# A change to a kernel

A Trainium2 kernel in Tile. Each change is traced through the code before it is run; then its result is given, and at the end why.

## The inputs

From the reference program:

~~~python
D_MODEL = 1024
BATCH = 1
SEQ = 256
DEPTH = 2
HEAD_DIM = 64
N_SB_HEADS = 12
SB_WIDTH = N_SB_HEADS * HEAD_DIM
N_MEM_HEADS = 4
MEM_WIDTH = N_MEM_HEADS * HEAD_DIM
MEM_TOKENS = 256
MIX_WIDTH = SB_WIDTH + MEM_WIDTH
POOL_WINDOWS = (2, 4, 8, 16)
N_POOL_GROUPS = len(POOL_WINDOWS)
POOL_WIDTH = SB_WIDTH
POOL_GROUP = POOL_WIDTH // N_POOL_GROUPS
D_FF = -(-8 * D_MODEL // (3 * 256)) * 256
SB_BLOCK = 128
N_A_LAYERS = DEPTH // 2
N_B_LAYERS = DEPTH - N_A_LAYERS
EPS = 1e-6
DEPTH_2 = 1
N_HEADS_A = 8
N_IDX_HEADS = 8
IDX_DIM = 32
TOPK_TOKENS = 256
N_HEADS_B = 8
N_KV_GROUPS_B = 2
HEADS_PER_GROUP = N_HEADS_B // N_KV_GROUPS_B
CMP_BLOCK = 32
CMP_STRIDE = 16
CMP_HIDDEN = 128
SLC_BLOCK = 64
N_SLC_BLOCKS = 16
WINDOW = 512
FORCED_SCORE = 1.0e4
N_BUCKETS = 32
MAX_DISTANCE = 128
D_FF_2 = 4 * D_MODEL
Q_BLOCK_A = 128
Q_BLOCK_B = 64
W_QA = N_HEADS_A * HEAD_DIM
W_KA = HEAD_DIM
W_VA = HEAD_DIM
W_QI = N_IDX_HEADS * IDX_DIM
W_KI = IDX_DIM
W_WI = N_IDX_HEADS
def setup_inputs(seed=0):
    out = dict(first_inputs(seed))
    for name, value in second_inputs(seed + 1).items():
        if name != "x":
            out[name + "_2"] = value
    return out
def setup_inputs(seed=0):
    import zlib
    import numpy as np
    out = dict(_drawn_inputs(seed))
    spreads = {}
    factors = {'mem_norm': 8.0,
     'kv_norm': 2.841,
     'b_norm_mix': 4.897,
     'norm_mix_2': 3.283,
     'cmp_pe_k_2': 8.0,
     'cmp_pe_v_2': 3.078,
     'norm_mlp_2': 3.141,
     'norm_final_2': 2.727}
    for name, (base, spread) in spreads.items():
        noise = np.random.default_rng([zlib.crc32(name.encode()), seed]).standard_normal(out[name].shape)
        drawn = base * np.exp(spread * noise) if base else spread * noise
        out[name] = __import__('jax').numpy.asarray(drawn.astype(out[name].dtype))
    for name, factor in factors.items():
        out[name] = (out[name] * factor).astype(out[name].dtype)
    return out
~~~

## The kernel

This version passes the check below. Parts that the changes do not touch are left out, as marked.

~~~python
import math
from collections import deque
import numpy as np
import concourse.bass as bass
import concourse.tile as tile
from concourse import mybir
F = mybir.dt.float32
R = mybir.dt.float32r
BF = mybir.dt.bfloat16
ACT = mybir.ActivationFunctionType
OP = mybir.AluOpType
AX = mybir.AxisListType
D = 1024
S = 256
NCH = 8
UNIT = 1024
RAW_BUFS = 6
SPLIT_BUFS = 6
AHEAD = 4
NEG = -1.0e30
TAKEN = -3.0e38
POOL_WINDOWS = (2, 4, 8, 16)
D_FF = 2816
D_FF_2 = 4096
OUT_ORDER = (6, 7, 0, 1, 2, 3, 4, 5)
IN2 = dict(q_a=0, k_a=512, v_a=576, q_i=640, k_i=896, w_i=928, q_b=936, kv_b=1448, g_b=2216, gates=2240)
GAINS = ("a_norm_mix", "mem_norm", "a_norm_ffn", "kv_norm", "b_norm_mix", "b_norm_ffn",
         "final_norm", "norm_mix_2", "norm_mlp_2")
def rows_block(w, ks, cols, kc=128):
    return [w[k * kc:(k + 1) * kc][:, cols] for k in ks]
def plan():
    units = []
    def add(name, pieces):
        n = sum(sum(c1 - c0 for c0, c1 in cs) for _, _, _, cs in pieces)
        assert n <= UNIT, (name, n)
        units.append((name, n, pieces))
    def wide(name, arr, cols, per):
        for i in range(NCH // per):
            add(f"{name}{i}", [(arr, (i * per + k) * 128, 128, cols) for k in range(per)])
    def tall(name, arr, cols):
        add(name, [(arr, k * 128, 128, cols) for k in range(NCH)])
    def deep(name, arr, rows):
        for k in rows:
            add(f"{name}{k}", [(arr, k * 128, 128, [(0, 1024)])])
    def ffn(p, up, down, width, gated):
        lag = 2 if gated else 4
        n = width // 128
        wide(f"{p}_up", up, [(0, 256), (width, width + 256)] if gated else [(0, 512)], 2)
        for c in range(lag, n):
            tall(f"{p}_g{c}", up, [(128 * c, 128 * c + 128)])
            if gated:
                tall(f"{p}_u{c}", up, [(width + 128 * c, width + 128 * c + 128)])
            deep(f"{p}_dn", down, [c - lag])
        deep(f"{p}_dn", down, range(n - lag, n))
# ... lines 55 to 94 left out
    for g in (2, 3, 0, 1):
        wide(f"c_g{g}_", "w_in_2", [(o["gates"] + 512 * g, o["gates"] + 512 * g + 512)], 2)
    for x in "ba":
        for h in range(2):
# ... lines 99 to 104 left out
def group_tiles():
    tiles = []
    for j in range(6):
        for i in range(8):
            g = i // 2
            if 192 * g < 128 * j + 128 and 192 * g + 192 > 128 * j:
                tiles.append((j, i))
    return tiles
class Kernel:
    def __init__(self, tc, ins, out, units):
        self.tc, self.nc, self.ins, self.out = tc, tc.nc, ins, out
        self.units = units
        self.pos = {u[0]: i for i, u in enumerate(units)}
        nc = self.nc
        self.V, self.A, self.G, self.T = nc.vector, nc.scalar, nc.gpsimd, nc.tensor
        self.now = self.hold = 0
        self.later = []
        self.pieces = deque()
        self.next_load = self.next_split = self.next_get = 0
        self.raw, self.split = {}, {}
    def load(self):
        i = self.next_load
        if i >= len(self.units):
            return
        self.next_load += 1
        n = self.units[i][1]
        self.raw[i] = self.wpool.tile([128, UNIT], F, name="raw", bufs=RAW_BUFS)
        self.nc.sync.dma_start(out=self.raw[i][:, :n], in_=self.ins["weights"][i, :, :n])
    def queue_split(self):
        i = self.next_split
# ... lines 135 to 138 left out
        hi = self.wpool.tile([128, UNIT], R, name="whi", bufs=SPLIT_BUFS)
        lo = self.wpool.tile([128, UNIT], R, name="wlo", bufs=SPLIT_BUFS)
# ... lines 141 to 143 left out
            def p0(a=a, b=b):
                self.A.activation(out=hi[:, a:b], in_=self.raw[i][:, a:b], func=ACT.Copy)
            def p1(a=a, b=b):
                self.V.tensor_tensor(out=lo[:, a:b], in0=self.raw[i][:, a:b], in1=hi[:, a:b].bitcast(F),
                                     op=OP.subtract)
                if b == n:
                    del self.raw[i]
                    self.load()
            self.pieces.append((i, p0))
            self.pieces.append((i, p1))
    def get(self, name):
        i = self.next_get
        assert self.units[i][0] == name, (name, self.units[i][0])
        self.next_get += 1
        while self.next_split <= i:
            self.queue_split()
        while self.pieces and self.pieces[0][0] <= i:
            self.pieces.popleft()[1]()
        while self.next_split <= min(i + AHEAD, len(self.units) - 1):
            self.queue_split()
        return self.split.pop(i)
    def tick(self):
        self.now += 1
        if self.later:
            due = [f for t, f in self.later if t <= self.now]
            self.later = [(t, f) for t, f in self.later if t > self.now]
            for f in due:
                f()
        if self.pieces:
            ahead = self.pieces[0][0] - self.next_get
            if ahead < 2 or self.now >= self.hold and (self.now % 2 == 0 or len(self.pieces) > 2):
                self.pieces.popleft()[1]()
    def defer(self, n, f):
        self.later.append((self.now + n, f))
    def flush(self):
        while self.later:
            self.later.sort(key=lambda x: x[0])
            self.later.pop(0)[1]()
    def bank(self, name, bufs=None):
        if bufs is None:
            bufs = {"mm": 2, "tr": 2}.get(name, 1)
        return self.psum.tile([128, 512], F, name=name, bufs=bufs)
    def mm3(self, out, a, b, ahi, bhi, start, stop):
        T = self.T
        (a_hi, a_lo), (b_hi, b_lo) = a, b
        T.matmul(out, a_hi[ahi], b_hi[bhi], start=start, stop=False)
        T.matmul(out, a_hi[ahi], b_lo[bhi], start=False, stop=False)
        T.matmul(out, a_lo[ahi], b_hi[bhi], start=False, stop=stop)
    def split_into(self, hi, lo, src, gain=None):
        if gain is None:
            self.A.activation(out=hi, in_=src, func=ACT.Copy)
            self.V.tensor_tensor(out=lo, in0=src, in1=hi.bitcast(F), op=OP.subtract)
        else:
            self.A.activation(out=hi, in_=src, func=ACT.Copy, scale=gain)
            self.V.scalar_tensor_tensor(out=lo, in0=src, scalar=gain, in1=hi.bitcast(F),
                                        op0=OP.mult, op1=OP.subtract)
    def new_set(self, name, chunks=8):
        return (self.sets.tile([128, chunks, 256], R, name=name + "hi"),
                self.sets.tile([128, chunks, 256], R, name=name + "lo"))
    TURN_BANKS = {(0, 0): ("tr", "tr"), (1, 0): ("acc0", "acc1"), (0, 1): ("acc2", "acc3"), (1, 1): ("tr", "tr")}
    TURN_AFTER = {(0, 0): 2, (1, 0): 3, (0, 1): 6, (1, 1): 3}
# ... lines 205 to 218 left out
    def table(self, func):
        self.A.activation(out=self.scrap, in_=self.mhalf, func=func)
    def rms(self, src, t, out):
        ss = self.small.tile([128, 2], F, name="ss", bufs=4)
        junk = self.small.tile([128, D], F, name="junk", bufs=1)
        self.A.activation(out=junk, in_=src[t], func=ACT.Square, accum_out=ss[:, 0:1])
        self.V.tensor_scalar(out=ss[:, 1:2], in0=ss[:, 0:1], scalar1=1.0 / D, scalar2=1e-6, op0=OP.mult, op1=OP.add)
        self.G.tensor_tensor(out=out[:, t:t + 1], in0=ss[:, 1:2], in1=self.mhalf, op=OP.pow)
    def spread(self, r, name):
        b = self.bank("tr")
        for t in range(2):
            self.T.transpose(b[:, t * 128:(t + 1) * 128], r[:, t:t + 1].to_broadcast([128, 128]), self.ident)
        o = self.small.tile([128, 256], F, name=name, bufs=2)
        self.A.activation(out=o, in_=b[:, :256], func=ACT.Copy)
        return o
# ... lines 234 to 250 left out
    def proj_tall(self, name, xs, done, bank="mm"):
        w = self.get(name)
        b = self.bank(bank)
        for k in range(NCH):
            self.mm3(b[:, :256], w, xs, (slice(None), slice(k * 128, k * 128 + 128)),
                     (slice(None), k), k == 0, k == NCH - 1)
            if k == NCH - 1:
                done(b[:, :256])
            if k % 2:
                self.tick()
                yield
# ... lines 262 to 278 left out
    def accs(self):
        return [[self.bank(f"acc{2 * t + h}") for h in range(2)] for t in range(2)]
    def residual(self, sets, tail=None, scale=None, part=None, wait=(8, 5)):
        def done(t, h, ps):
# ... lines 283 to 291 left out
            if sets is not None:
                self.defer(self.TURN_AFTER[t, h], lambda: self.norm_T(self.x, t, h, sets))
            if h == 1 and tail is not None:
                self.defer(wait[t], lambda: tail(t))
        return done
    def ffn(self, p, n, xs, r, done, gated):
# ... lines 298 to 300 left out
        first = tuple(wk.tile([128, lag, 256], R, name=x) for x in ("first_hi", "first_lo"))
        def new(c):
            parts[c] = tuple(wk.tile([128, 256], R, name=x, bufs=lag + 1) for x in ("fhi", "flo"))
            return parts[c]
        def wide_done(t, ps):
            a = wk.tile([128, 512], F, name="fa", bufs=2)
            s = wk.tile([128, 512], F, name="fs", bufs=2)
# ... lines 308 to 313 left out
            def turn():
                b = self.bank("tr")
                for c in range(lag):
                    parts[c] = (first[0][:, c], first[1][:, c])
                    self.T.transpose(b[:, c * 128:c * 128 + 128], a[:, c * 128:c * 128 + 128], self.ident)
                sl = (slice(None), slice(None), slice(t * 128, t * 128 + 128))
                self.split_into(first[0][sl], first[1][sl],
                                b[:, :lag * 128].rearrange("p (c t) -> p c t", c=lag))
            self.defer(4, turn)
        def split(c, a):
            hi, lo = new(c)
            self.split_into(hi, lo, a)
        def gate_done(ps):
            s = parts["s"] = wk.tile([128, 256], F, name="gs", bufs=2)
            self.V.tensor_tensor(out=s, in0=ps, in1=self.rb_ffn, op=OP.mult)
            self.A.activation(out=s, in_=s, func=ACT.Silu)
        def up_done(c):
            def done(ps):
                s = parts["s"]
                self.V.tensor_tensor(out=s, in0=s, in1=ps, op=OP.mult)
                split(c, s)
            return done
        def square_done(c):
            def done(ps):
                s = wk.tile([128, 256], F, name="gs", bufs=2)
                self.A.activation(out=s, in_=ps, func=ACT.Relu)
                self.V.tensor_tensor(out=s, in0=s, in1=s, op=OP.mult)
                split(c, s)
            return done
        if gated:
            self.defer(10, lambda: setattr(self, "rb_ffn", self.spread(r, "rb")))
        yield from self.proj_wide(f"{p}_up", xs, 512, 2, wide_done)
        acc = None
# ... lines 347 to 371 left out
    def copy_out(self, out, src):
        self.flip = not getattr(self, "flip", False)
        if self.flip:
            self.V.tensor_copy(out=out, in_=src)
        else:
            self.A.activation(out=out, in_=src, func=ACT.Copy)
    def mem_attention(self, pool, qT, kT, v, o_bank, finish, zbanks):
        jobs = []
        st = {}
        sums = pool.tile([128, 2, 4], F, name="msum")
        def job(n, t, hh):
            def scores():
                z = st[n] = self.bank(zbanks[n % len(zbanks)])
                sl = slice(64 * hh, 64 * hh + 64)
                for j in range(2):
                    self.T.matmul(z[:, j * 256:j * 256 + 256], qT[sl, j, t * 128:t * 128 + 128], kT[sl, j, :],
                                  start=True, stop=True)
                return True
            def weights():
                z = st[n]
                mx = self.small.tile([128, 4], F, name="mx", bufs=4)
                self.V.tensor_reduce(out=mx[:, 0:2], in_=z.rearrange("p (j s) -> p j s", j=2), axis=AX.X, op=OP.max)
                self.V.tensor_scalar(out=mx[:, 2:4], in0=mx[:, 0:2], scalar1=-1.0, scalar2=None, op0=OP.mult)
                p = st[n] = pool.tile([128, 512], F, name="p", bufs=3)
                for j in range(2):
                    h = 2 * j + hh
                    self.A.activation(out=p[:, j * 256:j * 256 + 256], in_=z[:, j * 256:j * 256 + 256], func=ACT.Exp,
                                      bias=mx[:, 2 + j:3 + j], accum_out=sums[:, t, h:h + 1])
            def turn():
                b = self.bank("tr")
                for c in range(4):
                    self.T.transpose(b[:, c * 128:c * 128 + 128], st[n][:, c * 128:c * 128 + 128], self.ident)
                pt = st[n] = pool.tile([128, 512], F, name="pt", bufs=2)
                self.copy_out(pt, b)
            def mix():
# ... lines 407 to 412 left out
                if n == 3:
                    rec = pool.tile([128, 2, 4], F, name="mrec")
                    self.V.reciprocal(out=rec, in_=sums)
                    o = pool.tile([128, 2, 256], F, name="os", bufs=2)
# ... lines 417 to 426 left out
    def feature_major(self, o, dst, c0):
        b = self.bank("tr")
        for c in range(2):
            for t in range(2):
                self.T.transpose(b[:, c * 256 + t * 128:c * 256 + t * 128 + 128],
                                 o[:, t, c * 128:c * 128 + 128], self.ident)
        hi, lo = dst
        self.split_into(hi[:, c0:c0 + 2], lo[:, c0:c0 + 2], b.rearrange("p (c t) -> p c t", c=2))
    def head_scores(self, z, q, k, rows, j, extra=None):
        sl = slice(rows, rows + 64)
        T = self.T
        T.matmul(z[:, 0:256], q[sl, j, 128:256], k[sl], start=True, stop=extra is None)
        if extra is not None:
            extra(z, 0)
        T.matmul(z[:, 256:384], q[sl, j, 0:128], k[sl, 0:128], start=True, stop=extra is None)
        if extra is not None:
            extra(z, 1)
    def head_turn(self, pool, p, name):
        b = self.bank("tr")
        for c in range(3):
            self.T.transpose(b[:, c * 128:c * 128 + 128], p[:, c * 128:c * 128 + 128], self.ident)
        pt = pool.tile([128, 384], F, name=name, bufs=2)
        self.copy_out(pt, b[:, :384])
        return pt
    def head_mix(self, o, pt, v0, v1):
        self.T.matmul(o(1), pt[:, 0:128], v0, start=True, stop=False)
        self.T.matmul(o(1), pt[:, 128:256], v1, start=False, stop=True)
        self.T.matmul(o(0), pt[:, 256:384], v0, start=True, stop=True)
    def run(self):
        tc = self.tc
        with tc.tile_pool(name="w", bufs=1) as self.wpool, \
                tc.tile_pool(name="keep", bufs=1) as self.keep, \
                tc.tile_pool(name="sets", bufs=1) as self.sets, \
                tc.tile_pool(name="small", bufs=1) as self.small, \
                tc.tile_pool(name="psum", bufs=1, space=bass.MemoryType.PSUM) as self.psum, \
                tc.tile_pool(name="dram", bufs=1, space=bass.MemoryType.DRAM) as self.dram, \
# ... lines 463 to 468 left out
    def go(self, *gens):
        live = deque(gens)
        while live:
            g = live.popleft()
            try:
                next(g)
                live.append(g)
            except StopIteration:
                pass
    def start(self):
        nc, ins, keep = self.nc, self.ins, self.keep
        self.x = [keep.tile([128, D], F, name=f"x{t}") for t in range(2)]
        self.gains = keep.tile([128, len(GAINS) * 8 + 6], F, name="gains")
        self.mhalf = keep.tile([128, 1], F, name="mhalf")
        self.V.memset(self.mhalf, -0.5)
        self.scrap = keep.tile([128, 1], F, name="scrap")
        def load_x(t, h):
            nc.sync.dma_start(out=self.x[t][:, h * 512:h * 512 + 512],
                              in_=ins["x"][t * 128:t * 128 + 128, h * 512:h * 512 + 512])
        load_x(0, 0)
        nc.scalar.dma_start(out=self.gains, in_=ins["gains"])
        self.table(ACT.Exp)
        self.load()
# ... lines 492 to 495 left out
        self.ident = keep.tile([128, 128], F, name="ident")
# ... lines 497 to 499 left out
        self.identb = keep.tile([128, 128], BF, name="identb")
        self.V.tensor_copy(out=self.identb, in_=self.ident)
        strict = self.small.tile([128, 128], F, name="strict")
# ... lines 503 to 505 left out
        self.strict = keep.tile([128, 128], BF, name="strictb")
# ... lines 507 to 510 left out
    def warm(self, n):
        b = self.bank("mm")
        for _ in range(n):
            self.T.transpose(b[:, 0:128], self.ident, self.ident)
    def gain(self, name):
        i = GAINS.index(name) * 8
        return self.gains[:, i:i + 8]
    def bias_tiles(self, pool):
        tab = pool.tile([33, 16], F, name="tab")
        hot = pool.tile([33, 512], F, name="hot")
        self.nc.gpsimd.dma_start(out=tab[0:32], in_=self.ins["rel_bias"])
        self.nc.gpsimd.dma_start(out=tab[32:33], in_=self.ins["below"])
        self.nc.gpsimd.dma_start(out=hot, in_=self.ins["hot"])
        def fill():
            b = self.bank("tr")
            self.T.matmul(b[:16, :], tab, hot, start=True, stop=True)
            row = pool.tile([16, 512], F, name="row")
            self.A.activation(out=row, in_=b[:16, :], func=ACT.Copy)
            d = self.dram.tile([16, 512], F, name="line")
            self.nc.gpsimd.dma_start(out=d, in_=row)
            self.H = self.keep.tile([128, 16, 256], F, name="H")
            self.nc.gpsimd.dma_start(out=self.H, in_=bass.AP(tensor=d.tensor, offset=d.offset + 128,
                                                             ap=[[1, 128], [512, 16], [1, 256]]))
        return fill
    def layer_a(self):
        tc, nc, ins = self.tc, self.nc, self.ins
        with tc.tile_pool(name="a", bufs=1) as pool:
            xs, ms = self.new_set("s1"), self.new_set("s2")
            mem2 = pool.tile([128, 2, D], F, name="phi")
            mem = [mem2[:, t] for t in range(2)]
            band_f = pool.tile([128, 4, 384], F, name="plo")
            def loads():
                for t in range(2):
                    nc.sync.dma_start(out=mem[t], in_=ins["mem"][t * 128:t * 128 + 128])
                nc.sync.dma_start(out=band_f, in_=ins["band"])
            self.defer(6, loads)
            fill_bias = self.bias_tiles(pool)
            r = self.small.tile([128, 2], F, name="r", bufs=2)
            rm = self.small.tile([128, 2], F, name="r", bufs=2)
            g = self.gain("a_norm_mix")
            for n, t, h in ((0, 0, 0), (1, 1, 0), (4, 0, 1), (5, 1, 1)):
                self.defer(n, lambda t=t, h=h: self.norm_T(self.x, t, h, [(xs, g)]))
            for t in range(2):
                self.defer(10, lambda t=t: self.rms(self.x, t, r))
            self.now -= 1
            self.tick()
            self.warm(8)
            u = (pool.tile([128, 2, 768], R, name="uhi"), pool.tile([128, 2, 768], R, name="ulo"))
            def u_done(c0):
                def done(t, ps):
                    n = ps.shape[-1]
                    self.split_into(u[0][:, t, c0:c0 + n], u[1][:, t, c0:c0 + n], ps, r[:, t:t + 1])
                return done
            gm = self.gain("mem_norm")
            n = 18
            for t in range(2):
                for h in range(2):
                    self.defer(n, lambda t=t, h=h: self.norm_T(mem, t, h, [(ms, gm)], ("tr", "tr") if h else ("acc2", "acc3")))
                    n += 3
                self.defer(n, lambda t=t: self.rms(mem, t, rm))
            band = pool.tile([128, 4, 384], R, name="band")
            band_lo = pool.tile([128, 4, 16], R, name="bandlo")
            def band_split():
                self.A.activation(out=band, in_=band_f, func=ACT.Copy)
                self.V.tensor_tensor(out=band_lo, in0=band_f[:, :, 0:16], in1=band[:, :, 0:16].bitcast(F),
                                     op=OP.subtract)
            self.defer(28, band_split)
            self.defer(34, fill_bias)
            self.go(self.proj_wide("a_u", xs, 512, 2, u_done(0)))
            self.go(self.proj_wide("a_v", xs, 256, 4, u_done(512), banks=("acc0", "acc1")))
            rb = self.spread(r, "rb")
            qm = pool.tile([128, 2, 256], F, name="qm")
            def q_done(dst, scale, rb):
                def done(ps):
                    self.V.scalar_tensor_tensor(out=dst, in0=ps, scalar=scale, in1=rb, op0=OP.mult, op1=OP.mult)
                return done
# ... lines 587 to 589 left out
            pooled = (pool.tile([96, 8, 256], R, name="phi"), pool.tile([96, 8, 256], R, name="plo"))
# ... lines 591 to 601 left out
            mk = {l: pool.tile([128, 2, 256], F, name="mk" + l) if l == "a" else
                  self.keep.tile([128, 2, 256], F, name="mk" + l) for l in "ab"}
            mv = {l: [pool.tile([128, 256], F, name=f"mva{t}") if l == "a" else
                      self.keep.tile([128, 256], F, name=f"mvb{t}") for t in range(2)] for l in "ab"}
            self.mk, self.mv = mk, mv
            def mk_done(dst):
                def done(ps):
                    self.V.tensor_tensor(out=dst, in0=ps, in1=rmb, op=OP.mult)
                return done
            def mv_done(dst):
                def done(t, ps):
                    self.A.activation(out=dst[t], in_=ps, func=ACT.Copy, scale=rm[:, t:t + 1])
                return done
# ... lines 615 to 630 left out
            def more():
                for c in range(2):
                    yield from self.proj_tall(f"b_mk{c}", ms, mk_done(mk["b"][:, c]))
                yield from self.proj_wide("b_mv", ms, 256, 4, mv_done(mv["b"]))
            self.go(self.mem_attention(pool, qm, mk["a"], mv["a"], o_bank,
                                       lambda o: self.defer(3, lambda: self.feature_major(o, cat, 6)),
                                       ["acc0", "acc1", "acc2"]), more())
            xs = self.new_set("s2")
            self.table(ACT.Silu)
            r = self.small.tile([128, 2], F, name="r", bufs=2)
            self.go(self.deep("a_out", range(8), lambda k: (cat, k), self.accs(),
                              self.residual([(xs, self.gain("a_norm_ffn"))], lambda t: self.rms(self.x, t, r))))
        with tc.tile_pool(name="af", bufs=1) as self.ffn_pool:
            self.xs_k, self.xs_q = self.new_set("s1"), self.new_set("s2")
            self.r = self.small.tile([128, 2], F, name="r", bufs=2)
# ... lines 646 to 648 left out
    def layer_b(self):
        tc, nc = self.tc, self.nc
        xk, xq, r = self.xs_k, self.xs_q, self.r
        with tc.tile_pool(name="b", bufs=1) as pool:
            v = [pool.tile([128, 768], F, name=f"v{t}") for t in range(2)]
            def v_done(c0):
                def done(t, ps):
                    n = ps.shape[-1]
                    self.A.activation(out=v[t][:, c0:c0 + n], in_=ps, func=ACT.Copy, scale=r[:, t:t + 1])
                return done
            n = 8
            for h in range(2):
                for t in range(2):
                    self.defer(n, lambda t=t, h=h: self.norm_T(self.x, t, h, [(xq, self.gain("b_norm_mix"))]))
                    n += 3
            self.go(self.proj_wide("b_v", xk, 512, 2, v_done(0)))
            self.go(self.proj_wide("b_w", xk, 256, 4, v_done(512)))
            rb = self.spread(r, "rb")
            kT = pool.tile([128, 6, 256], F, name="kT")
            qT = pool.tile([128, 6, 256], F, name="qT")
            qm = pool.tile([128, 2, 256], F, name="qm")
            ready = [0]
            def projections():
                for c in range(6):
                    yield from self.proj_tall(f"b_k{c}", xk, self.q_done(kT[:, c], 1.0, rb))
                    yield from self.proj_tall(f"b_q{c}", xq, self.q_done(qT[:, c], 0.125, rb))
                    ready[0] = c + 1
            zeros = pool.tile([128, 256], F, name="zeros")
            self.G.memset(zeros, 0.0)
            E = [pool.tile([128, 384], F, name=f"E{i}") for i in range(3)]
            for e in E:
                self.G.memset(e[:, 255:384:128], 1.0)
            cat = (pool.tile([128, 8, 256], R, name="cathi"), pool.tile([128, 8, 256], R, name="catlo"))
            st, ob = {}, {}
            def extra(z, i):
                sl = slice(128, 256) if i == 0 else slice(256, 384)
                self.T.matmul(z[:, sl], self.identb, self.strict, start=False, stop=True)
            def job(h):
                j, rows = h // 2, 64 * (h % 2)
                def scores():
                    if ready[0] <= j:
                        return False
                    z = st[h] = self.bank(f"acc{h % 3}")
                    self.head_scores(z, qT, kT[:, j], rows, j, extra)
                    return True
                def weights():
                    z, e = st[h], E[h % 3]
                    sig = pool.tile([128, 384], F, name="p", bufs=3)
                    nt = pool.tile([128, 384], F, name="nt", bufs=2)
                    self.A.activation(out=nt, in_=z[:, :384], func=ACT.Sigmoid, scale=-1.0)
                    self.A.activation(out=sig, in_=z[:, :384], func=ACT.Sigmoid)
                    for a, b in ((0, 256), (256, 384)):
                        n = b - a - 1
                        self.V.tensor_tensor_scan(out=e[:, a:b - 1][:, ::-1], data0=nt[:, a + 1:b][:, ::-1],
                                                  data1=zeros[:, :n], initial=1.0, op0=OP.mult, op1=OP.add)
                    self.V.tensor_tensor(out=sig, in0=sig, in1=e, op=OP.mult)
                    st[h] = sig
                def turn():
                    st[h] = self.head_turn(pool, st[h], "pt")
                def mix():
                    if h % 4 == 0:
                        ob[h // 4] = self.bank("acc3" if h < 8 else "mm")
                    o = ob[h // 4]
                    hh = h % 4
                    self.head_mix(lambda t: o[:, t * 256 + hh * 64:t * 256 + hh * 64 + 64], st[h],
                                  v[0][:, h * 64:h * 64 + 64], v[1][:, h * 64:h * 64 + 64])
                    if hh == 3:
                        os = pool.tile([128, 2, 256], F, name="os", bufs=2)
                        self.A.activation(out=os, in_=o.rearrange("p (t c) -> p t c", t=2), func=ACT.Copy)
                        self.defer(2, lambda: self.feature_major(os, cat, h // 4 * 2))
                return scores, weights, turn, mix
            for c in range(2):
                self.go(self.proj_tall(f"b_qm{c}", xq, self.q_done(qm[:, c], 0.125, rb)))
            def attention():
                yield from self.mem_attention(pool, qm, self.mk["b"], self.mv["b"], self.bank("acc3"),
                                              lambda o: self.defer(3, lambda: self.feature_major(o, cat, 6)),
                                              ["acc0", "acc1", "acc2"])
                self.table(ACT.Sigmoid)
                yield from self.pipeline([job(h) for h in range(12)])
            self.go(projections(), attention())
            self.table(ACT.Silu)
            xs = self.new_set("s1")
            r = self.small.tile([128, 2], F, name="r", bufs=2)
            self.go(self.deep("b_out", OUT_ORDER, lambda k: (cat, k), self.accs(),
                              self.residual([(xs, self.gain("b_norm_ffn"))], lambda t: self.rms(self.x, t, r))))
        with tc.tile_pool(name="bf", bufs=1) as self.ffn_pool:
            self.xs = self.new_set("s1")
            self.gg = self.keep.tile([128, 8], F, name="gg")
            self.V.tensor_tensor(out=self.gg, in0=self.gain("final_norm"), in1=self.gain("norm_mix_2"), op=OP.mult)
            self.wide_gain = self.keep.tile([128, D], F, name="widegain")
            nc.gpsimd.dma_start(out=self.wide_gain, in_=self.ins["final_norm"].to_broadcast([128, D]))
            self.r1 = self.keep.tile([128, 2], F, name="r1")
            self.r12 = self.keep.tile([128, 2], F, name="r12")
            def tail(t):
                ss = self.small.tile([128, 4], F, name="ss4", bufs=2)
                junk = self.small.tile([128, D], F, name="junk")
                self.A.activation(out=junk, in_=self.x[t], func=ACT.Square, accum_out=ss[:, 0:1])
                self.V.tensor_scalar(out=ss[:, 1:2], in0=ss[:, 0:1], scalar1=1.0 / D, scalar2=1e-6, op0=OP.mult, op1=OP.add)
                self.G.tensor_tensor(out=self.r1[:, t:t + 1], in0=ss[:, 1:2], in1=self.mhalf, op=OP.pow)
                self.V.tensor_tensor(out=self.x[t], in0=self.x[t], in1=self.wide_gain, op=OP.mult)
                def second():
                    junk = self.small.tile([128, D], F, name="junk")
                    self.A.activation(out=junk, in_=self.x[t], func=ACT.Square, scale=self.r1[:, t:t + 1],
                                      accum_out=ss[:, 2:3])
                    self.V.tensor_scalar(out=ss[:, 3:4], in0=ss[:, 2:3], scalar1=1.0 / D, scalar2=1e-6,
                                         op0=OP.mult, op1=OP.add)
                    self.G.tensor_tensor(out=ss[:, 0:1], in0=ss[:, 3:4], in1=self.mhalf, op=OP.pow)
                    self.V.tensor_tensor(out=self.r12[:, t:t + 1], in0=ss[:, 0:1], in1=self.r1[:, t:t + 1], op=OP.mult)
                self.defer(3, second)
            self.go(self.ffn("b", D_FF // 128, xs, r, self.residual([(self.xs, self.gg)], tail, part=r, wait=(12, 10)), True))
    def block_two(self):
        tc, nc, ins = self.tc, self.nc, self.ins
        xs, r = self.xs, self.r12
        H = self.H
        with tc.tile_pool(name="c", bufs=1) as pool:
            gates = pool.tile([128, 2, 2048], F, name="gates")
            w2 = {x: pool.tile([128, 2, 64], F, name="w2" + x) for x in "kv"}
            pe = {x: pool.tile([128, 16], F, name="pe" + x) for x in "kv"}
            hmask = pool.tile([128, 8], F, name="hmask")
            cb = pool.tile([128, 2, 8, 16], F, name="cb")
            def small_loads():
                for i, x in enumerate("kv"):
                    nc.sync.dma_start(out=pe[x], in_=ins["cmp_pe_" + x])
                    for j in range(2):
                        nc.sync.dma_start(out=w2[x][:, j], in_=ins["cmp_w2_" + x])
                nc.sync.dma_start(out=hmask, in_=ins["hmask"])
                self.G.memset(cb, NEG)
                self.G.tensor_copy(out=cb[:, 1, :, 0:15], in_=H[:, 8:16, 0:225:16][:, :, ::-1])
                self.G.tensor_copy(out=cb[:, 0, :, 0:7], in_=H[:, 8:16, 0:97:16][:, :, ::-1])
            self.defer(6, small_loads)
            for i, x in enumerate("kv"):
                self.defer(36 + 6 * i, lambda i=i, x=x: nc.sync.dma_start(out=gates[:, i], in_=ins["cmp_w1_" + x]))
            tok = [pool.tile([128, 352], F, name=f"tok{t}") for t in range(2)]
            def tok_done(t, ps):
                self.A.activation(out=tok[t], in_=ps, func=ACT.Copy, scale=r[:, t:t + 1])
            self.go(self.proj_wide("c_tok", xs, 352, 2, tok_done))
            wi = [tok[t][:, 0:8] for t in range(2)]
            va = [tok[t][:, 32:96] for t in range(2)]
            vs = [tok[t][:, 96:224] for t in range(2)]
            vw = [tok[t][:, 224:352] for t in range(2)]
            sg = pool.tile([128, 2, 24], F, name="sg")
            def branch_gates():
                for t in range(2):
                    self.A.activation(out=sg[:, t], in_=tok[t][:, 8:32], func=ACT.Exp, scale=-1.0)
                self.V.tensor_scalar(out=sg, in0=sg, scalar1=1.0, scalar2=None, op0=OP.add)
                self.V.reciprocal(out=sg, in_=sg)
            f = {}
            for n, c in (("qi", 2), ("ki", 1), ("ks", 1), ("kw", 1), ("ka", 1), ("qb", 4)):
                f[n] = pool.tile([128, c, 256], F, name=n)
            def feat(n, c=0, scale=1.0, bank="mm"):
                return self.proj_tall(f"c_{n}{c if f[n].shape[1] > 1 else ''}", xs,
                                      self.q_done(f[n][:, c], scale, rb), bank)
            score = pool.tile([128, 384], F, name="score")
            selneg = pool.tile([128, 384], BF, name="selneg")
            zs = deque(["acc0", "acc1"])
            def index_scores():
                for h in range(8):
                    rows = slice(32 * (h % 4), 32 * (h % 4) + 32)
                    z = self.bank(zs[0])
                    zs.rotate(1)
                    q = f["qi"][rows, h // 4]
                    k = f["ki"][rows, 0]
                    tp = (32 * (h % 4), 0)
                    self.T.matmul(z[:, 0:256], q[:, 128:256], k, start=True, stop=True, tile_position=tp)
                    self.T.matmul(z[:, 256:384], q[:, 0:128], k[:, 0:128], start=True, stop=True, tile_position=tp)
                    s = pool.tile([128, 512], F, name="tmp", bufs=2)
                    self.A.activation(out=s[:, :384], in_=z[:, :384], func=ACT.Relu, scale=1.0 / 16)
                    for t, sl in ((1, slice(0, 256)), (0, slice(256, 384))):
                        if h == 0:
                            self.V.tensor_scalar(out=score[:, sl], in0=s[:, sl], scalar1=wi[t][:, h:h + 1],
                                                 scalar2=None, op0=OP.mult)
                        else:
                            self.V.scalar_tensor_tensor(out=score[:, sl], in0=s[:, sl], scalar=wi[t][:, h:h + 1],
                                                        in1=score[:, sl], op0=OP.mult, op1=OP.add)
                    yield
                for sl in (slice(128, 256), slice(256, 384)):
                    self.G.affine_select(out=score[:, sl], in_=score[:, sl], pattern=[[-1, 128]], base=0,
                                         channel_multiplier=1, compare_op=OP.is_ge, fill=NEG)
                yield
                for it in range(8):
                    for sl in (slice(0, 256), slice(256, 384)):
                        top = self.small.tile([128, 8], F, name="top", bufs=2)
                        self.V.max(out=top, in_=score[:, sl])
                        self.V.match_replace(out=score[:, sl], in_to_replace=top, in_values=score[:, sl],
                                             imm_value=TAKEN)
                        yield
                self.V.tensor_scalar(out=selneg, in0=score, scalar1=-2.0e38, scalar2=NEG, op0=OP.is_gt, op1=OP.mult)
                yield
            blk, hid = {}, {}
            ekv = pool.tile([128, 2, 2, 258], F, name="oa")
            gkv = pool.tile([128, 2, 16, 2, 15], F, name="qa")
            def cmp_done(x):
                def done(ps):
                    e = ekv[:, "kv".index(x)]
                    self.V.tensor_tensor(out=e[0:64, 0, 1:257], in0=ps[0:64], in1=rb[0:64], op=OP.mult)
                    self.V.tensor_tensor(out=e[64:128, 1, 0:256], in0=ps[64:128], in1=rb[64:128], op=OP.mult)
                    nc.gpsimd.dma_start(out=e[64:128, 0, 0:256], in_=e[0:64, 0, 1:257])
                    nc.gpsimd.dma_start(out=e[0:64, 1, 1:257], in_=e[64:128, 1, 0:256])
                    blk[x] = e
                return done
            def cmp_gather(x):
                e = blk[x]
                g = blk[x] = gkv[:, "kv".index(x)]
                for i in range(2):
                    v = e[:, i, 1:257].rearrange("p (c j l) -> p c j l", j=8, l=2)[:, :, :, 0]
                    pb = pe[x][:, :, None]
                    self.V.tensor_tensor(out=g[:, 0:8, i, :], in0=v[:, 0:15].rearrange("p c j -> p j c"),
                                         in1=pb[:, 0:8].to_broadcast([128, 8, 15]), op=OP.add)
                    self.V.tensor_tensor(out=g[:, 8:16, i, :], in0=v[:, 1:16].rearrange("p c j -> p j c"),
                                         in1=pb[:, 8:16].to_broadcast([128, 8, 15]), op=OP.add)
            def cmp_hidden(x):
                b = self.bank("mm")
                for j in range(16):
                    self.T.matmul(b[:30, 0:128], blk[x][:, j].rearrange("p g c -> p (g c)"),
                                  gates[:, "kv".index(x), j * 128:j * 128 + 128], start=j == 0, stop=j == 15)
                    if j % 3 == 2:
                        self.tick()
                        yield
                h = pool.tile([30, 128], F, name="gelu" + x)
                self.A.activation(out=h, in_=b[:30, 0:128], func=ACT.Gelu_apprx_tanh)
                hid[x] = h
            def cmp_turn(x):
                b = self.bank("mm")
                self.T.transpose(b[:, 0:30], hid[x], self.ident[:30, :30])
                h = hid[x] = pool.tile([128, 2, 4, 16], F, name="hid" + x)
                self.G.memset(h, 0.0)
                self.A.activation(out=h[:, :, :, 0:15], func=ACT.Copy,
                                  in_=b[:, 0:30].rearrange("p (g c) -> p g c", g=2)[:, :, None, :].to_broadcast([128, 2, 4, 15]))
            kcc = pool.tile([128, 2, 15], F, name="kcc")
            vcc = pool.tile([128, 8, 64], F, name="vcc")
            def cmp_out():
                b = self.bank("mm")
                self.T.matmul(b[:, 0:30], w2["k"].rearrange("p i d -> p (i d)"), hid["k"][:, :, 0, 0:15],
                              start=True, stop=True)
                self.A.activation(out=kcc, in_=b[:, 0:30].rearrange("p (g c) -> p g c", g=2), func=ACT.Copy)
                b = self.bank("mm")
                self.T.matmul(b[:, 0:64], hid["v"].rearrange("p g r c -> p (g r c)"), w2["v"][:, 0],
                              start=True, stop=True)
                self.V.tensor_tensor(out=vcc, in0=b[:, None, 0:64].to_broadcast([128, 8, 64]),
                                     in1=hmask[:, :, None].to_broadcast([128, 8, 64]), op=OP.mult)
            ob = pool.tile([128, 2, 512], F, name="ob")
            sums = {x: pool.tile([128, 2, 8], F, name="sum" + x) for x in "swac"}
            st = {}
            def o_close(x, banks, out, gate):
                c = self.small.tile([128, 2, 8], F, name="coef", bufs=2)
# ... lines 894 to 897 left out
                for t in range(2):
# ... lines 899 to 903 left out
                    else:
                        tmp = pool.tile([128, 512], F, name="tmp", bufs=2)
                        self.V.tensor_tensor(out=tmp.rearrange("p (h d) -> p h d", d=64), in0=src, in1=cbc, op=OP.mult)
                        self.V.tensor_tensor(out=out[:, t], in0=out[:, t], in1=tmp, op=OP.add)
            def soft_jobs(x, q, k, v, bias0, banks, out, gate, order, extra=None):
                jobs = []
                n_last = order[-1]
                def job(n, h, rows, j, vv, bi):
                    key = (x, n)
                    def scores():
                        z = st[key] = self.bank(zs[0])
                        zs.rotate(1)
                        self.head_scores(z, q, k, rows, j, extra)
                        return True
                    def weights():
                        z = st[key]
                        p = st[key] = pool.tile([128, 384], F, name="pw", bufs=3)
                        mx = self.small.tile([128, 4], F, name="mx", bufs=4)
# ... lines 922 to 932 left out
                    def turn():
                        st[key] = self.head_turn(pool, st[key], "pt")
                    def mix():
                        if n == 0:
                            banks.extend([self.bank("acc2"), self.bank("acc3")])
                        self.head_mix(lambda t: banks[t][:, h * 64:h * 64 + 64], st[key], vv[0], vv[1])
                        if n == 7:
                            o_close(x, banks, out, gate)
# ... lines 941 to 949 left out
            def cmp_attention():
                lg = pool.tile([128, 2, 8, 16], F, name="lg")
# ... lines 952 to 965 left out
                mx = pool.tile([128, 16], F, name="cmx")
# ... lines 967 to 977 left out
                pt = pool.tile([128, 384], F, name="pt", bufs=2)
# ... lines 979 to 987 left out
            def gate_done(g):
                def done(t, ps):
                    self.A.activation(out=gates[:, t, g * 512:g * 512 + 512], in_=ps, func=ACT.Copy,
                                      scale=r[:, t:t + 1])
                return done
            def projections():
# ... lines 994 to 1006 left out
                f["qa"] = pool.tile([128, 4, 256], F, name="qa")
# ... lines 1008 to 1020 left out
            def kk_done(ps):
                for sl, n, to in ((slice(64, 128), "ki", slice(0, 64)), (slice(0, 64), "ka", slice(64, 128))):
                    self.V.tensor_tensor(out=f[n][sl, 0], in0=ps[sl], in1=rb[sl], op=OP.mult)
                    nc.sync.dma_start(out=f[n][to, 0], in_=f[n][sl, 0])
            self.go(self.proj_tall("c_kk", xs, kk_done, "acc2"))
            for c in range(2):
                self.go(feat("qi", c, bank=f"acc{c}"))
            def attention():
                yield from self.pipeline(soft_jobs("s", f["qb"], f["ks"][:, 0], vs, 8, [], ob, 1, list(range(8))))
                yield from self.pipeline(soft_jobs("w", f["qb"], f["kw"][:, 0], vw, 8, [], ob, 2, list(range(8))))
                yield from cmp_attention()
                def sel(z, i):
                    sl = slice(0, 256) if i == 0 else slice(256, 384)
                    self.T.matmul(z[:, sl], self.identb, selneg[:, sl], start=False, stop=True)
                oa = f["oa"] = pool.tile([128, 2, 512], F, name="oa")
                yield from self.pipeline(soft_jobs("a", f["qa"], f["ka"][:, 0], va, 0, [], oa, None, list(range(8)),
                                                   extra=sel))
            self.beside(projections(), index_scores(), attention(), 31)
            obT = (self.sets.tile([128, 8, 256], R, name="s2hi"), self.sets.tile([128, 8, 256], R, name="s2lo"))
            for c in range(2):
                self.feature_major(ob[:, :, c * 256:c * 256 + 256], obT, 2 * c)
            for half in (2, 3, 0, 1):
                for t in range(2):
                    def sigmoid(g=gates[:, t, half * 512:half * 512 + 512]):
                        self.A.activation(out=g, in_=g, func=ACT.Sigmoid)
                    self.defer({2: 0, 3: 5, 0: 10, 1: 15}[half] + t, sigmoid)
            def branch(x, half, first):
                ps = [self.bank("mm") for _ in range(2)]
# ... lines 1049 to 1051 left out
                for t in range(2):
                    for k in range(4):
                        self.mm3(ps[t], obT, us[k // 2], (slice(None), base + k, slice(t * 128, t * 128 + 128)),
                                 (slice(None), slice(k % 2 * 512, k % 2 * 512 + 512)), k == 0, k == 3)
                        if k == 3:
                            gsl = gates[:, t, off + half * 512:off + half * 512 + 512]
                            self.V.tensor_tensor(out=gsl, in0=ps[t], in1=gsl, op=OP.mult)
                            if x == "a":
                                other = gates[:, t, 1024 + half * 512:1536 + half * 512]
                                self.V.tensor_tensor(out=gsl, in0=gsl, in1=other, op=OP.add)
                        self.tick()
# ... lines 1063 to 1069 left out
            def mix_T(half):
                for c in (2 * half, 2 * half + 1):
                    self.feature_major(gates[:, :, c * 256:c * 256 + 256], mixT, 2 * c)
            self.go(branch("a", 0, False))
            self.defer(3, lambda: mix_T(0))
            self.go(branch("a", 1, False))
            self.flush()
            acc = self.accs()
            xs3 = self.new_set("s2")
            r3 = self.small.tile([128, 2], F, name="r", bufs=2)
            self.defer(3, lambda: mix_T(1))
            self.go(self.deep("c_out", range(8), lambda k: (mixT, k), acc,
                              self.residual([(xs3, self.gain("norm_mlp_2"))], lambda t: self.rms(self.x, t, r3), self.r1)))
        with tc.tile_pool(name="cf", bufs=1) as pool:
            self.ffn_pool = pool
            wide = pool.tile([128, D], F, name="widefinal")
            nc.gpsimd.dma_start(out=wide, in_=ins["norm_final"].to_broadcast([128, D]))
            rr = self.small.tile([128, 2], F, name="rr")
            self.defer(16, lambda: self.V.tensor_tensor(out=rr, in0=r3, in1=r3, op=OP.mult))
            ss = [pool.tile([128, 5], F, name=f"ssf{t}") for t in range(2)]
            xw = {}
            def last(t, h, ps):
# ... lines 1092 to 1094 left out
                junk = pool.tile([128, 512], F, name="junkf", bufs=2)
                self.A.activation(out=junk, in_=xs, func=ACT.Square, accum_out=q[:, h:h + 1])
                if h == 0:
                    xw[t] = pool.tile([128, D], F, name="xw", bufs=2)
# ... lines 1099 to 1105 left out
                if t == 0:
                    self.defer(3, lambda: store(t))
                else:
                    store(t)
            def store(t):
                q = ss[t]
                for i, eng in ((0, nc.scalar), (1, nc.sync)):
                    o = pool.tile([128, 512], F, name="out", bufs=4)
                    part = xw[t][:, i * 512:i * 512 + 512]
                    if i == 0:
                        self.A.activation(out=o, in_=part, func=ACT.Copy, scale=q[:, 4:5])
                    else:
                        self.V.tensor_scalar(out=o, in0=part, scalar1=q[:, 4:5], scalar2=None, op0=OP.mult)
                    eng.dma_start(out=self.out[t * 128:t * 128 + 128, i * 512:i * 512 + 512], in_=o)
            self.go(self.ffn("c", D_FF_2 // 128, xs3, r3, last, False))
            self.flush()
    def beside(self, main, index, att, start):
        live = [main, index]
        n = 0
        while live:
            n += 1
            if n == start:
                live.append(att)
            for g in list(live):
                try:
                    next(g)
                except StopIteration:
                    live.remove(g)
def t5_bucket(n):
    n = np.maximum(n, 0)
    nf = np.maximum(n, 1).astype(np.float32)
    large = 16 + (np.log(nf / np.float32(16)) / np.float32(math.log(8.0)) * np.float32(16)).astype(np.int32)
    return np.where(n < 16, n, np.minimum(large, 31))
# ... lines 1139 to 1152 left out
def kernel(**inputs):
    import concourse.bacc as bacc
    from concourse.bass_utils import run_bass_kernel_spmd
    nc, arrays = program(**inputs)
    r = run_bass_kernel_spmd(nc, [arrays], core_ids=[0])
    return r.results[0]["out"].reshape(1, S, D)
def program(**inputs):
# ... lines 1160 to 1190 left out
    for x in "kv":
        arrays["cmp_w1_" + x] = np.ascontiguousarray(
            a[f"cmp_w1_{x}_2"][0].reshape(16, 128, 128).transpose(1, 0, 2)).reshape(128, 2048)
        arrays["cmp_w2_" + x] = a[f"cmp_w2_{x}_2"][0]
        arrays["cmp_pe_" + x] = np.ascontiguousarray(a[f"cmp_pe_{x}_2"][0].reshape(16, 128).T)
    arrays.update(constants())
    nc = bacc.Bacc("TRN2", target_bir_lowering=False, num_devices=1)
    ins = {k: nc.dram_tensor("in_" + k, v.shape, mybir.dt.from_np(v.dtype), kind="ExternalInput").ap()
           for k, v in arrays.items()}
    out = nc.dram_tensor("out", (S, D), F, kind="ExternalOutput").ap()
    with tile.TileContext(nc) as tc:
        Kernel(tc, ins, out, units).run()
    return nc, {"in_" + k: v for k, v in arrays.items()}
~~~

## The check

Each version is built for the chip and then run in the instruction-level simulator with its race detector on. The run must end, and the outputs must be finite and agree with the reference within bounds. A version can fail by a data race, a semaphore race, a deadlock, NaN or inf, wrong values, a read of memory that it has not written, or a refusal by the build. The simulator fills memory that was never written with NaN and refuses most reads of bytes that still belong to an earlier tile. Tile gives a tile its slot at its first write; tiles of one tag take their slots in the order in which the code first writes them, while other ready work may be reordered; a deadlock over slots is found when the kernel is built. The race detector takes semaphore waits and drains, with what follows from them, as order. Queue order serves between TensorE's matmuls and transposes, except in the row-tile case below; on another engine it does not order a compute instruction's write after an earlier compute instruction's read, whatever the distance. It also counts as data races, when nothing orders them, two engines on one PSUM bank and 32-partition quadrant, reads included; two matmuls from different row tiles of one tiling mode into one bank and quadrant; and two Pool instructions in which different Q7 cores both read or both write the same 16 partitions, the cores being counted from each operand's start partition. A wait on an engine's compute instruction covers its earlier compute instructions. Most reads of SBUF or PSUM bytes last written under another tensor's name are refused, padding included.

## Change 1, to the kernel above

~~~diff
--- before.py
+++ after.py
@@ -777,7 +777,7 @@
                 self.G.tensor_copy(out=cb[:, 0, :, 0:7], in_=H[:, 8:16, 0:97:16][:, :, ::-1])
             self.defer(6, small_loads)
             for i, x in enumerate("kv"):
-                self.defer(36 + 6 * i, lambda i=i, x=x: nc.sync.dma_start(out=gates[:, i], in_=ins["cmp_w1_" + x]))
+                self.defer(20 + 8 * i, lambda i=i, x=x: nc.sync.dma_start(out=gates[:, i], in_=ins["cmp_w1_" + x]))
             tok = [pool.tile([128, 352], F, name=f"tok{t}") for t in range(2)]
             def tok_done(t, ps):
                 self.A.activation(out=tok[t], in_=ps, func=ACT.Copy, scale=r[:, t:t + 1])
~~~

### Trace

1. The diff has one hunk, inside `block_two`. The two deferred loads of `cmp_w1_k` and `cmp_w1_v` into `gates[:, 0]` and `gates[:, 1]` move from delays 36 and 42 to delays 20 and 28. Buffer: `gates`, `[128, 2, 2048]` fp32, pool "c", 16 KiB per partition. Queue: `nc.sync`. No shape, tag, bank or pool changes.

2. Who else touches `gates` before the loads? `gates` is created first in pool "c" and has no printed write before them. Its later readers are `cmp_hidden` (`gates[:, "kv".index(x), j * 128:j * 128 + 128]`), then `gate_done` writes `gates[:, t, g * 512:...]`, and the sigmoids, `branch` and `mix_T` read that. The first write is the k load in both versions, so the slot is taken there.

3. When do the callbacks fire? `defer` stores `self.now + n`, and `tick` runs entries with `t <= self.now`. `self.now` at the defers is N. Before: N+36 and N+42. After: N+20 and N+28. `c_tok` is `proj_wide` with per = 2, so 4 units; its tick count is in left out lines. Later come `c_kk` (4 ticks, since `k % 2` is true at k = 1, 3, 5, 7) and `c_qi0`, `c_qi1` (4 each): 12 ticks for these three. Then `beside` runs `projections`.

4. Could the new firing point precede something it needs? The lambda reads `gates`, `ins` and the bound `i`, `x`. `gates` is bound before the defer, and `ins["cmp_w1_k"]` is an input array. No later Python name is involved, so no NameError arises from firing early.

5. Could the load fire after its reader in program order? Moving earlier makes that less likely. `cmp_hidden` sits in `projections`, after `cmp_done` and `cmp_gather`; its exact position is left out. If k at N+36 preceded `cmp_hidden("k")`, N+20 does too. The relation to `gate_done` is similar: it overwrites `gates` after `cmp_hidden`, and both loads come even earlier than before.

6. Does anything in pool "c" share the memory? `gates` has its own tag, "gates", bufs = 1, used once. But the bytes may have belonged to pool "bf", whose scope closed before "c" opened. Tile orders the first write of `gates` after the release of earlier tiles at that address. Leftover work of block B could still be using those tiles: `residual(..., wait=(12, 10))` defers `tail`, and `tail` defers `second` by 3. These touch `self.x`, `self.small` and `self.keep` tiles; none is in "bf". The ffn's own deferred `turn` uses delay 4 and fires during the ffn. Hence no callback in the printed lines writes a "bf" tile after N.

7. Slot deadlock: the sync queue also carries `raw` loads (`self.nc.sync.dma_start(out=self.raw[i]...)`). A `gates` load waiting on the release of "bf" memory holds later raw loads on that queue. Does that release need those later raw loads? All bf matmuls consume units `b_dn*`, whose loads were issued before: `get` asks for the last of them before `c_tok0`, and a unit's `raw` load precedes its split in program order. So the waited-for work depends only on earlier loads. The cycle does not close. With N+20 the loads sit behind even more completed program text than the `small_loads` at N+6, which write other "c" tiles on the same queue.

8. Do the deferred loads collide with another callback? `small_loads` fires at N+6, writing `pe`, `w2`, `hmask`, `cb`. `norm_T` callbacks from B's residual fire within N + 6 or so, `tail` at up to N+12 and `second` at up to N+15. `self.x` and `junk` are disjoint from `gates`. At N+20 and N+28 none of these shares a byte.

9. Race with readers: the load's write and the `cmp_hidden` matmuls are a tracked RAW pair on one tile, with a semaphore generated. The `gate_done` activation writing over `gates[:, t]` is WAR against the matmuls and WAW against the DMA. All are derived from tile accesses. The DMA completion rule (full increment of 16) in the Trainium skill's DMA page holds through that wait. Each load has 128 partitions and 8 KiB rows, 1 MiB, with far fewer than 65,535 descriptors per engine.

10. If slots are taken at first write, could an earlier first write raise the peak? `gates` spans pool "c"'s reserved space with its own tag, so no other tag takes its bytes. Space does not change.

11. Values: the loaded bytes are the same and no write to `gates` falls between the old and new positions. A write there would need `gate_done` before N+42, which would have been clobbered by the old load; the new position moves away from that.

12. Forecast: the riskiest new access is the earlier first write of `gates[:, 0]`, over bytes perhaps freed from "bf". It is closed by the pool's release ordering and by the fact that its predecessors need only earlier loads. No printed line supports a fault; a pass is expected.

Verdict before the run: it passes the check (chance of passing: 95 in 100).

### Result

The version passed the check.

## Why change 1 passed

A near version read memory that it had not written, or went out of bounds:

~~~text
RuntimeError: Attempt to read data for sbuf tensor gates_6449 (id: 870) accessed memory that's potentially conflicting with
  - first_hi_4476 (line 301, 
~~~

From that version to this one:

~~~diff
--- before.py
+++ after.py
@@ -778,5 +778,5 @@
             self.defer(6, small_loads)
             for i, x in enumerate("kv"):
-                self.defer(50 + 8 * i, lambda i=i, x=x: nc.sync.dma_start(out=gates[:, i], in_=ins["cmp_w1_" + x]))
+                self.defer(20 + 8 * i, lambda i=i, x=x: nc.sync.dma_start(out=gates[:, i], in_=ins["cmp_w1_" + x]))
             tok = [pool.tile([128, 352], F, name=f"tok{t}") for t in range(2)]
             def tok_done(t, ps):
~~~

The fragile point is whether both loads are written into the program before `cmp_hidden` reads `gates[:, "kv".index(x), j * 128:j * 128 + 128]`. These two deferred callbacks issue nothing until `tick` finds `t <= self.now`, so their delay fixes their place in the program text. Tile derives a wait for a read only from writes already traced. A load traced after the reader is no producer for it.

The line that keeps this right is `self.defer(20 + 8 * i, ...)`: the k load becomes due at 20 and the v load at 28 ticks after the defers. The version before used 36 and 42 and is the stated passing kernel, so both loads only move further ahead of the same reader.

The near version differs only in `50 + 8 * i`, which gives 50 and 58. Its message reports a read of `gates_6449` that conflicts with `first_hi_4476`. `first_hi` is a tile of `ffn`, likely of block B's, whose pool closed before pool "c" opened. At least one load was therefore traced too late. The message does not name the reading instruction; likely it is a `cmp_hidden` matmul. Which half was late is not shown.

The rule that untraced writes order nothing follows from how `defer` and Tile's access tracking work; the refusal comes from the message.

On a chip. No chip run of this version is shown, and a pass in the simulator leaves that open.

The trace in hindsight. The forecast was right. Step 5 decided it: the delays shrink, so a load that preceded `cmp_hidden` at 36 or 42 still does at 20 or 28. It rested on the passing version, because the position of `cmp_hidden` inside `projections` is left out. Step 12 then named as riskiest the bytes "perhaps freed from "bf"" and the pool release; the near run points to the load-before-read order instead.

Step 7 is false where it says "all bf matmuls consume units `b_dn*`": `ffn` also takes `b_up`, `b_g` and `b_u` units. These come before the last `b_dn` unit, so its conclusion stands. The result settles that doubt about a slot cycle, since the build completed.

To carry over. When the delay of a deferred load changes, check that the callback still fires, counted in ticks, before the first traced reader of that tile; a smaller delay keeps this order if the larger one had it, provided the old bytes are released and no write falls between.
